# A change to a kernel

A Trainium2 kernel in Tile for eight cores. Each change is traced through the code before it is run; then its result is given, and at the end why.

## The inputs

From the reference program:

~~~python
D_MODEL = 1024
BATCH = 1
SEQ = 1024
DEPTH = 2
CTX_LEN = 256
GRID_W = 64
ROPE_BASE = 10000.0
Q_BLOCK = 128
RMS_EPS = 1e-6
LN_EPS = 1e-5
A_WIDTH = 512
A_KERNEL = 31
B_HEADS = 4
B_HEAD_DIM = 64
B_V_DIM = 2 * B_HEAD_DIM
B_QK_COLS = B_HEADS * 2 * B_HEAD_DIM
B_WIDTH = B_HEADS * B_V_DIM
AB_IN = 2 * A_WIDTH + 2 * B_QK_COLS + B_WIDTH
AB_OUT = A_WIDTH + B_WIDTH
C_HEADS = 16
C_NOPE = 64
C_ROPE = 32
C_V = 64
C_Q_RANK = 768
C_KV_RANK = 256
C_IN = C_Q_RANK + C_KV_RANK + C_ROPE
FFN_HIDDEN = 2816
FFN_KERNEL = 3
N_EVEN = (DEPTH + 1) // 2
N_ODD = DEPTH // 2
kernel_name = 'hybrid_conv_diffattn_mla_dit_trunk'
_drawn_inputs = setup_float32
def setup_float32(seed: int = 0) -> dict:
    key = jax.random.key(0)
    ks = iter(jax.random.split(key, 40))
    def nrm(shape, scale):
        return jax.random.normal(next(ks), shape, jnp.float32) * scale
    def gain(shape):
        return 1.0 + nrm(shape, 0.05)
    D = D_MODEL
    F = FFN_HIDDEN
    return {
        'x': nrm((BATCH, SEQ, D), 1.0),
        'c': nrm((BATCH, D), 1.0),
        'ctx': nrm((BATCH, CTX_LEN, D), 1.0),
        'c_ctx': nrm((D,), 1.0),
        'ada_w': nrm((DEPTH, D, 6 * D), 0.5 * D ** -0.5),
        'ada_b': nrm((DEPTH, 6 * D), 0.02),
        'norm_mix_pre': gain((DEPTH, D)),
        'norm_mix_post': gain((DEPTH, D)),
        'norm_ffn_pre': gain((DEPTH, D)),
        'norm_ffn_post': gain((DEPTH, D)),
        'ffn_w_up': nrm((DEPTH, D, 2 * F), D ** -0.5),
        'ffn_conv_w': nrm((DEPTH, FFN_KERNEL, F), FFN_KERNEL ** -0.5),
        'ffn_conv_b': nrm((DEPTH, F), 0.02),
        'ffn_w_down': nrm((DEPTH, F, D), F ** -0.5),
        'ab_w_in': nrm((N_EVEN, D, AB_IN), D ** -0.5),
        'a_conv_w': nrm((N_EVEN, A_KERNEL, A_WIDTH), A_KERNEL ** -0.5),
        'a_conv_b': nrm((N_EVEN, A_WIDTH), 0.02),
        'a_ln_g': gain((N_EVEN, A_WIDTH)),
        'a_ln_b': nrm((N_EVEN, A_WIDTH), 0.02),
        'b_lambda': nrm((N_EVEN, 4, B_HEAD_DIM), 0.1),
        'b_subln': gain((N_EVEN, B_V_DIM)),
        'ab_w_out': nrm((N_EVEN, AB_OUT, D), AB_OUT ** -0.5),
        'c_w_in': nrm((N_ODD, D, C_IN), D ** -0.5),
        'c_q_norm': gain((N_ODD, C_Q_RANK)),
        'c_kv_norm': gain((N_ODD, C_KV_RANK)),
        'c_w_uq': nrm((N_ODD, C_Q_RANK, C_HEADS * (C_NOPE + C_ROPE)), C_Q_RANK ** -0.5),
        'c_w_ukv': nrm((N_ODD, C_KV_RANK, C_HEADS * (C_NOPE + C_V)), C_KV_RANK ** -0.5),
        'c_w_out': nrm((N_ODD, C_HEADS * C_V, D), (C_HEADS * C_V) ** -0.5),
    }
def setup_float32(seed=0):
    import zlib
    import numpy as np
    out = dict(_drawn_inputs(seed))
    spreads = {}
    factors = {'norm_mix_pre': 3.671,
     'norm_ffn_post': 2.856,
     'ffn_conv_b': 7.992,
     'a_conv_b': 7.653,
     'a_ln_g': 5.226,
     'a_ln_b': 8.0,
     'b_lambda': 7.274,
     'b_subln': 3.791,
     'c_q_norm': 8.0,
     'c_kv_norm': 3.805}
    for name, (base, spread) in spreads.items():
        noise = np.random.default_rng([zlib.crc32(name.encode()), seed]).standard_normal(out[name].shape)
        drawn = base * np.exp(spread * noise) if base else spread * noise
        out[name] = jnp.asarray(drawn.astype(out[name].dtype))
    for name, factor in factors.items():
        out[name] = (out[name] * factor).astype(out[name].dtype)
    return out
def setup_inputs():
    return {k: jnp.asarray(v).astype(jnp.bfloat16) for k, v in setup_float32(0).items()}
~~~

## The kernel

This version passes the check below. Parts that the changes do not touch are left out, as marked.

~~~python
import numpy as np
import concourse.bass as bass
import concourse.tile as tile
from concourse import mybir
from concourse.libnrt import PhysicalAddress
from concourse.replica_groups import get_dma_mask_from_physical, logical_to_physical_core_id
BF = mybir.dt.bfloat16
F32 = mybir.dt.float32
HF = mybir.dt.float16
ACTF = mybir.ActivationFunctionType
ALU = mybir.AluOpType
AX = mybir.AxisListType
P = 128
GROUPS = [list(range(8))]
RMS_EPS = 1e-6
LN_EPS = 1e-5
LAMBDA_INIT = 0.2
def input_shard_spec():
    return {}
def rope_tables(dim, pos_rows, pos_cols):
    half = dim // 4
    inv = 10000.0 ** (-np.arange(half, dtype=np.float64) / half)
    ar = inv[:, None] * pos_rows[None, :]
    ac = inv[:, None] * pos_cols[None, :]
    ang = np.concatenate([ar, ar, ac, ac], axis=0)
    return np.cos(ang).astype(np.float32), np.sin(ang).astype(np.float32)
def rot_matrix(dim):
    half = dim // 4
    m = np.zeros((dim, dim), np.float32)
    for base in (0, dim // 2):
        for i in range(half):
            m[base + half + i, base + i] = -1.0
            m[base + i, base + half + i] = 1.0
    return m
def kernel(tc, ins, outs):
# ... lines 36 to 42 left out
    t1 = np.tile(np.stack([cos1, sin1], 1).reshape(32, 2, 8, 128).transpose(2, 0, 1, 3), (1, 4, 1, 1))
# ... lines 44 to 56 left out
def body(tc, nc, ins, out, pid, tab0, tab1, cst, emt, es):
# ... lines 58 to 60 left out
    uid = [0]
    def nm(s):
        uid[0] += 1
        return f"{s}_{uid[0]}"
    def ps_mm():
        return pp.tile([P, 512], F32, tag="mm", bufs=3, name=nm("mm"))
    def ps_mx():
        return pp.tile([P, 512], F32, tag="mx", bufs=2, name=nm("mx"))
    def ps_o():
        return pp.tile([P, 512], F32, tag="o", bufs=2, name=nm("o"))
    def ps_t(dt=F32):
        return pp.tile([P, 512] if dt == F32 else [P, 1024], dt, tag="t", bufs=1, name=nm("t"))
    WS = 4224
    def wslot():
        return wp.tile([P, WS], BF, tag="w", name=nm("w"))
    def wslot2():
        return wqp.tile([P, WS], BF, tag="w2", bufs=3, name=nm("v"))
    def act(o, i, f, **k):
        nc.scalar.activation(o, i, f, **k)
    def tables(name):
        tc.keep_in_program_order(nc.scalar.preload_act_table_set(name))
    LNEXP, SILU = "natural_log_exp_and_others", "silu_and_others"
    tables(LNEXP)
    pin = tc.keep_in_program_order
    def coll(outt, send, pattern, key):
        with tc.collective(replica_groups=GROUPS, shared_outs=[outt], sems=1) as cc:
            (recv,) = cc.sems
            kw = {key: pattern}
            inc = cc.remote_dma_broadcast_einops(outt, send, remote_sem=recv, **kw)
            cc.wait_inc(recv, 16, acquire=[outt])
    cstf = cp.tile([P, 384], F32, name="cstf")
    nc.scalar.dma_start(out=cstf[:], in_=cst[:])
    cstb = cp.tile([P, 384], BF, name="cstb")
    nc.vector.tensor_copy(cstb[:], cstf[:])
    cst16 = cp.tile([P, 384], HF, name="cst16")
    nc.vector.tensor_copy(cst16[:], cstf[:])
    ident = cstb[:, 0:128]
    ident16 = cst16[:, 0:128]
    identf = cstf[:, 0:128]
    rot0 = cst16[:, 128:256]
    rot1 = cst16[:, 256:384]
    ones = cp.tile([P, 128], BF, name="ones")
    nc.vector.memset(ones[:], 1.0)
    eps_r = cp.tile([P, 1], F32, name="eps_r")
    nc.vector.memset(eps_r[:], RMS_EPS)
    onesf = cp.tile([P, 128], F32, name="onesf")
    nc.vector.memset(onesf[:], 1.0)
    crow = cp.tile([2, 128], BF, name="crow")
    nc.sync.dma_start(out=crow[0:1, :], in_=ins["c"][:, bass.ds(pid * 128, 128)])
    nc.sync.dma_start(out=crow[1:2, :], in_=ins["c_ctx"][bass.ds(pid * 128, 128)].unsqueeze(0))
    vrow = cp.tile([P, 5, 128], BF, name="vrow")
    nc.vector.memset(vrow[:], 0.0)
    lrow = cp.tile([16, 64], BF, name="lrow")
    VOFF = {}
    def vload(eng, key, t, r, src, n):
        eng.dma_start(out=vrow[r:r + n, t, :], in_=src)
        VOFF[key] = t * 128 + r
    vload(nc.scalar, "ada_b", 0, 0, ins["ada_b"][:, :].rearrange("l (a b) -> (l a) b", b=128), 96)
    vload(nc.scalar, "mix_pre", 0, 96, ins["norm_mix_pre"][:, :].rearrange("l (a b) -> (l a) b", b=128), 16)
    vload(nc.scalar, "mix_post", 0, 112, ins["norm_mix_post"][:, :].rearrange("l (a b) -> (l a) b", b=128), 16)
    def ada_src(l, c0, n):
        return ins["ada_w"][l, bass.ds(pid * 128, 128), c0:c0 + n]
    edge = cp.tile([P, 2], F32, name="edge")
    nc.gpsimd.dma_start(out=vrow[0:1, 4, 0:64], in_=ins["a_conv_b"][:, bass.ds(pid * 64, 64)])
# ... lines 125 to 147 left out
    MS = {mybir.EngineType.Activation, mybir.EngineType.DVE, mybir.EngineType.SP, mybir.EngineType.Pool}
# ... lines 149 to 151 left out
    xres = cp.tile([P, 8, C0], F32, name="xres")
    xa = pa.tile([P, 1024], BF, name="xa")
    xb = pa.tile([38, 1024], BF, name="xb")
# ... lines 155 to 158 left out
    win = pa.tile([P, 8, 384], BF, name="win")
    wsrc = ins["ab_w_in"][0].rearrange("(k p) n -> p k n", p=128)
    adasA = cp.tile([P, 32], F32, name="adasA")
# ... lines 162 to 164 left out
    cT = cp.tile([P, 2], BF, name="cT")
    pt = ps_t(BF)
    nc.tensor.transpose(pt[:, 0:2], crow[:, :], ident[0:2, 0:2])
    csig = cp.tile([P, 2], F32, name="csig")
# ... lines 169 to 174 left out
    M0, M1 = mods
    def ada_mm(ps, tiles):
        for j, w in enumerate(tiles):
            nc.tensor.matmul(ps[:, 2 * j:2 * j + 2], lhsT=w, rhs=cT[:], start=True, stop=True)
    def ada_post(raw, lms, key):
        n = 16 * len(lms)
        tot = cp.tile([P, n], F32, name=f"adat{key}")
        nc.vector.tensor_reduce(tot[:], raw[:].rearrange("p r f -> p f r"), axis=AX.X, op=ALU.add)
        for j, (l, m) in enumerate(lms):
            mod = cp.tile([P, 8, 2], F32, name=f"mod{l}{m}")
            nc.vector.tensor_tensor(mod[:], tot[:, 16 * j:16 * j + 16].rearrange("p (a v) -> p a v", v=2),
                                    vcol("ada_b", l * 48 + m * 8, 8).unsqueeze(2).to_broadcast([P, 8, 2]), op=ALU.add)
            if m in (0, 3):
                mods[l]["b1" if m == 0 else "b2"] = mod
            else:
                nme, g, plus = {1: ("s1", "mix_pre", 1.0), 2: ("g1", "mix_post", 0.0), 4: ("s2", "ffn_pre", 1.0), 5: ("g2", "ffn_post", 0.0)}[m]
                t = cp.tile([P, 8, 2], F32, name=f"{nme}_{l}")
                nc.vector.scalar_tensor_tensor(t[:], mod[:], plus, vcol(g, l * 8, 8).unsqueeze(2).to_broadcast([P, 8, 2]), op0=ALU.add, op1=ALU.mult)
                mods[l][nme] = t
    ps = ps_o()
    ada_mm(ps, [adaA[:, j * 128:(j + 1) * 128] for j in range(16)])
    rawA = cp.tile([P, 8, 32], F32, name="rawA")
    ssq = pa.tile([P, 2], F32, name="ssq")
    nc.vector.memset(ssq[:, 1:2], 1.0)
    rst = pa.tile([P, 2], F32, name="rst")
    xn = pa.tile([P, 1024], HF, name="xn")
    xnc = pa.tile([32, 1024], HF, name="xnc")
    hsend = pa.tile([P, 8, 160], HF, name="hsend")
    hx = [pa.tile([P, 8, 4, 160], HF, name=f"hx{i}") for i in range(2)]
    hc = pa.tile([P, 8, 256], HF, name="hc")
# ... lines 205 to 208 left out
    act(rst[:], rst[:], ACTF.Exp, scale=-0.5)
    nc.vector.tensor_scalar(xn[:], xa[:], rst[:, 0:1], None, op0=ALU.mult)
    nc.vector.tensor_scalar(xnc[:], xb[0:32], rst[0:32, 1:2], None, op0=ALU.mult)
    nc.vector.tensor_copy(adasA[:], ps[:, 0:32])
    ptx = pp.tile([P, 1024], HF, tag="mm", bufs=3, name="ptx")
    ptc = pp.tile([P, 1024], HF, tag="mm", bufs=3, name="ptc")
# ... lines 215 to 218 left out
    vT = cp.tile([P, 544], F32, name="vT")
    pt0 = ps_o()
    nc.tensor.matmul(pt0[:, 0:128], lhsT=vrow[:, 0, :], rhs=ident, start=True, stop=True)
    nc.vector.tensor_copy(vT[:, 0:128], pt0[:, 0:128])
    pt0 = ps_o()
    pin(nc.tensor.matmul(pt0[:, 0:32], lhsT=vrow[0:32, 4, :], rhs=ident[0:32, 0:32], start=True, stop=True))
    nc.vector.tensor_copy(vT[:, 512:544], pt0[:, 0:32])
    for i in range(2):
        ks = slice(4 * i, 4 * i + 4)
        nc.vector.tensor_copy(hsend[:, ks, 0:128], ptx[:].rearrange("p (k t) -> p k t", t=128)[:, ks])
        act(hsend[:, ks, 128:160], ptc[:, 0:256].rearrange("p (k t) -> p k t", t=32)[:, ks], ACTF.Copy)
# ... lines 230 to 236 left out
    rope = pa.tile([P, 2, 1024], HF, name="rope")
# ... lines 238 to 243 left out
    more_vloads()
    def xh(c0, n, k):
        if c0 == 0 and n == 256:
            return hx[k // 4][:, :, k % 4, 128:160]
        if c0 < 256:
            return hc[:, k, c0:c0 + n]
        r = (c0 - 256) // 128
        h = hx[k // 4]
        return h[:, r, k % 4, 0:128] if n == 128 else h[:, r:r + n // 128, k % 4, 0:128]
    def vcol(key, i=0, n=1):
        o = VOFF[key] + i
        return vT[:, o:o + n]
    wx = pa.tile([P, 8, 384], HF, name="wx")
    wc = pa.tile([P, 8, 384], HF, name="wc")
    b1b = pa.tile([P, 8, 2], HF, name="b1b")
# ... lines 259 to 268 left out
    qab = pb.tile([P, 2, 2], F32, name="qab")
    qsc = pb.tile([P, 1], F32, name="qsc")
    nc.vector.memset(qsc[0:64], 0.125)
    nc.vector.memset(qsc[64:128], 1.0)
    nc.vector.tensor_scalar(qab[:, 0, :], pbias[:, 0:2], qsc[:], None, op0=ALU.mult)
    nc.vector.tensor_copy(qab[:, 1, :], pbias[:, 2:4])
    vbias = pa.tile([P, 2, 128], F32, name="vbias")
    pvb = ps_o()
    for v in range(2):
        for k in range(8):
# ... lines 279 to 281 left out
    diag = pb.tile([P, 31, 128], HF, name="diag")
    for t in range(31):
        nc.gpsimd.tensor_scalar(diag[:, t, :], ident16, vcol("acw", t), 1.0, op0=ALU.mult, op1=ALU.mult)
    segs = [(256, 512, wx, 0), (768, 512, wx, 0), (0, 256, wc, 1)]
    u = pb.tile([P, 700], HF, name="u")
    nc.vector.memset(u[:], 0.0)
    for c0, n, w, v in segs:
        ps = ps_mm()
        for k in range(8):
            nc.tensor.matmul(ps[:, 0:n], lhsT=w[:, k, 256:384], rhs=xh(c0, n, k), start=(k == 0), stop=(k == 7))
        gp = ps
        sg = pa.tile([64, 512], F32, tag="sg", bufs=2, name=nm("sg"))
        act(sg[:, 0:n], gp[64:128, 0:n], ACTF.Sigmoid, bias=qab[64:128, 1, v:v + 1])
        def glu(dst, a, b):
            nc.vector.scalar_tensor_tensor(dst, gp[0:64, a:b], qab[0:64, 1, v:v + 1], sg[:, a:b], op0=ALU.add, op1=ALU.mult)
        if c0 == 0:
            glu(u[0:64, 557:557 + 143], 0, 143)
            glu(u[64:128, 542:542 + 143], 113, 256)
        elif c0 == 256:
            glu(u[0:64, 15:527], 0, 512)
            glu(u[64:128, 0:15], 497, 512)
# ... lines 303 to 306 left out
    qT = pb.tile([P, 1280], HF, name="qT")
    kT = pb.tile([P, 1280], HF, name="kT")
# ... lines 309 to 311 left out
    for c0, n, w, v in segs:
        ps = ps_mm()
# ... lines 314 to 318 left out
        else:
            raw = pa.tile([P, 512], HF, tag="raw", bufs=2, name=nm("raw"))
# ... lines 321 to 323 left out
            ta = pa.tile([P, 512], F32, tag="ta", bufs=2, name=nm("ta"))
            tb = pa.tile([P, 512], F32, tag="tb", bufs=2, name=nm("tb"))
# ... lines 326 to 331 left out
    usend = pb.tile([64, 8, C0], HF, name="usend")
    osend = pb.tile([P, 8, C0], HF, name="osend")
# ... lines 334 to 338 left out
    def conv_taps(n):
        for ps, c0, w, t in taps[:n]:
            nc.tensor.matmul(ps[:, 0:w], lhsT=diag[:, t, :], rhs=u[:, c0 + t:c0 + t + w], start=(t == 0), stop=(t == 30))
        del taps[:n]
    def conv_out():
        for h in range(2):
            act(usend[:, 4 * h:4 * h + 4, 133:165], conv_c_ps[64 * h:64 * h + 64, 0:128].rearrange("p (a b) -> p a b", b=32),
                ACTF.Identity, bias=acb[64 * h:64 * h + 64])
            act(usend[:, 4 * h:4 * h + 4, 2:130], conv_x_ps[64 * h:64 * h + 64, :].rearrange("p (a b) -> p a b", b=128),
                ACTF.Identity, bias=acb[64 * h:64 * h + 64])
    def halos(t):
        nc.gpsimd.tensor_copy(t[:, 1:8, 0:2], t[:, 0:7, 128:130])
        nc.gpsimd.tensor_copy(t[:, 0:7, 130:132], t[:, 1:8, 2:4])
        nc.gpsimd.tensor_copy(t[:, 1:8, 132:133], t[:, 0:7, 164:165])
        nc.gpsimd.tensor_copy(t[:, 0:7, 165:166], t[:, 1:8, 133:134])
    def interleave(*gens):
        gens = [g for g in gens if g is not None]
        while gens:
            for g in list(gens):
                if next(g, 1) == 1:
                    gens.remove(g)
    def g_rowmax(pool, qsl, ksl, rp, qt_n, chunks, qcol0, dst_row, first=False):
        nch = len(chunks)
        nms = []
        for qi in range(qt_n):
            pmx = pool.tile([P, 3], F32, tag="pm", bufs=4, name=nm("pm"))
            nmx = pool.tile([P, 1], HF, tag="nmx", bufs=8, name=nm("nmx"))
# ... lines 366 to 380 left out
    def pipeline(blocks, rm, ex, pv, before=(), extra={}):
# ... lines 382 to 396 left out
    CH = [(0, 512), (512, 512), (1024, 256)]
    def g_exp0(qcol0, qt_n, kts, bi):
        eT = eTs[bi % 2]
        nq = qt_n * 128
        for kt in range(kts):
            ps = ps_mm()
            nc.tensor.matmul(ps[:, 0:nq], lhsT=kT[:, kt * 128:(kt + 1) * 128], rhs=qT[:, qcol0:qcol0 + nq], start=True, stop=True)
            act(eT[:, kt, 0:nq], ps[:, 0:nq], ACTF.Exp)
            yield 0
    def rm0(qcol0, qt_n, kts):
        return g_rowmax(pb, qT, kT, 64, qt_n, CH if kts == 10 else [(0, 256)], qcol0, qT[64:65, qcol0:qcol0 + qt_n * 128])
    def g_pv0(qcol0, qt_n, kts, bi):
        eT = eTs[bi % 2]
        for qi in range(qt_n):
# ... lines 411 to 417 left out
            on = pb.tile([P, 128], HF, tag="on", bufs=3, name=nm("on"))
# ... lines 419 to 428 left out
    eTs = [pb.tile([P, 10, 512], HF, tag="eT", bufs=2, name=nm("eT")) for _ in range(2)]
    urecv = pb.tile([64, 8, C0], HF, name="urecv")
    adasB = pb.tile([P, 160], F32, name="adasB")
    rawB = pb.tile([P, 8, 160], F32, name="rawB")
    def ada_b():
        psB = ps_o()
        ada_mm(psB, adaB)
        nc.vector.tensor_copy(adasB[:], psB[:, 0:160])
        coll(rawB[:], adasB[:], "R p f -> S p R f", "repeat")
    adaB = []
    def gate(w, src):
        nc.gpsimd.tensor_copy(w[0:1, 0:1], src)
    for l, c0, n in ((0, 2048, 4096), (1, 0, 3072), (1, 3072, 3072)):
# ... lines 442 to 445 left out
    rz0 = pb.tile([P, 10], F32, name="rz0")
    BL0 = [(256, 2, 10), (512, 4, 10), (1024, 2, 10), (0, 2, 2)]
    va = pb.tile([P, 10, 129], HF, name="va")
# ... lines 449 to 451 left out
    def g_v():
        for i in range(10):
            w, v = (wc, 1) if i < 2 else (wx, 0)
            ps = ps_mx()
            for k in range(8):
                nc.tensor.matmul(ps[:, 0:128], lhsT=xh(i * 128, 128, k), rhs=w[:, k, 128:256], start=(k == 0), stop=(k == 7))
            nc.vector.tensor_tensor(va[:, i, 0:128], ps[:, 0:128], vbias[:, v, :], op=ALU.add)
            yield 0
    def g_taps():
        while taps:
            conv_taps(6)
            yield 0
# ... lines 464 to 468 left out
    pt = ps_t(BF)
# ... lines 470 to 472 left out
    pt = ps_t(BF)
# ... lines 474 to 484 left out
    lT = cp.tile([64, 16], F32, name="lT")
    pt = ps_t(BF)
    nc.tensor.transpose(pt[0:64, 0:16], lrow[:, :], ident[0:16, 0:16])
    nc.vector.tensor_copy(lT[:], pt[0:64, 0:16])
    pa_cm.__exit__(None, None, None)
    wq_cm = tc.sbuf_pool(name="wq", bufs=3, side="right", reuse_waits="tile")
    wqp = es.enter_context(wq_cm)
    pm_cm = tc.sbuf_pool(name="pm", bufs=1, reuse_waits="tile")
    pm = pm_cm.__enter__()
    lamt = cp.tile([P, 4, 64], BF, name="lamt")
    nc.sync.dma_start(out=lamt[:], in_=ins["b_lambda"][:, :, :].to_broadcast([P, 4, 64]))
    lamp = cp.tile([P, 2, 64], F32, name="lamp")
    pin(nc.vector.tensor_tensor(lamp[:], lamt[:, 0:4:2, :], lamt[:, 1:4:2, :], op=ALU.mult))
    lams = cp.tile([P, 2], F32, name="lams")
    nc.vector.tensor_reduce(lams[:], lamp[:], axis=AX.X, op=ALU.add)
    act(lams[:], lams[:], ACTF.Exp)
    nlam = cp.tile([P, 1], F32, name="nlam")
    nc.vector.tensor_tensor(nlam[:], lams[:, 1:2], lams[:, 0:1], op=ALU.subtract)
    nc.vector.tensor_scalar(nlam[:], nlam[:], -LAMBDA_INIT, None, op0=ALU.add)
    sub8 = cp.tile([P, 1], F32, name="sub8")
    nc.vector.tensor_scalar(sub8[:], vcol("subln"), 1.0 - LAMBDA_INIT, None, op0=ALU.mult)
    yaT = pm.tile([P, 4, C0], HF, name="yaT")
    usq = pm.tile([64, 8, C0], BF, name="usq")
    mu = pm.tile([64, C0], F32, name="mu")
    var = pm.tile([64, C0], F32, name="var")
    un = pm.tile([64, 8, C0], F32, name="un")
# ... lines 511 to 535 left out
    interleave(g_pv0(*BL0[3], 3))
    halos(osend)
    orecv = pb.tile([P, 8, C0], HF, name="orecv")
    coll(orecv[:], osend[:], "R p S f -> S p R f", "rearrange")
    ada_post(rawB, [(0, m) for m in range(2, 6)] + [(1, m) for m in range(6)], "B")
    tables(SILU)
    for r in range(8):
        act(yaT[64 * (r % 2):64 * (r % 2) + 64, r // 2, :], un[:, r, :], ACTF.Silu, scale=lT[:, r:r + 1], bias=lT[:, 8 + r:9 + r])
    tables(LNEXP)
    def load_rows(src, kts, n, per, g=None, alt=()):
        tiles = []
        for a in range(0, kts, per):
            m = min(per, kts - a)
            w = wslot2() if a // per in alt else wslot()
            v = w[:, 0:m * n].rearrange("p (k n) -> p k n", n=n)
            if g is not None:
                gate(w, g)
            nc.sync.dma_start(out=v, in_=src[:, a:a + m, :])
            tiles.append(v)
        return lambda k: tiles[k // per][:, k % per, :]
    def load_up(l, order, g):
        src = ins["ffn_w_up"][l].rearrange("(k p) n -> p k n", p=128)
        ch = {}
        for c in range(6):
            n = 512 if c < 5 else 256
            for s in (1, 0):
                i = 2 * c + 1 - s
                w = wslot2() if i in order else wslot()
                v = w[:, 0:8 * n].rearrange("p (k n) -> p k n", n=n)
                if i < len(g) and g[i] is not None:
                    gate(w, g[i])
                nc.sync.dma_start(out=v, in_=src[:, :, s * 2816 + c * 512:s * 2816 + c * 512 + n])
                ch[(c, s)] = v
        return lambda s, j, k: ch[(j // 4, s)][:, k, (j % 4) * 128:(j % 4) * 128 + 128]
    def load_down(l, alt):
        return load_rows(ins["ffn_w_down"][l].rearrange("(k p) n -> p k n", p=128), 22, 1024, 4, alt=alt)
    wo0 = load_rows(ins["ab_w_out"][0].rearrange("(k p) n -> p k n", p=128), 8, 1024, 4, g=rawA[0:1, 0, 0:1])
    def rstd_from(pool, ps, C, inv_n):
        r = pool.tile([P, C], F32, tag="rstd", bufs=2, name=nm("rstd"))
        act(r[:], ps, ACTF.Ln, scale=inv_n, bias=eps_r[:])
        act(r[:], r[:], ACTF.Exp, scale=-0.5)
        return r
    GRP = ((0, 2), (2, 4), (4, 6))
    PGRP = ((6, 7), (7, 8))
    def warm(src, n):
        ps = ps_o()
        w = src.shape[-1]
        for _ in range(n):
            nc.tensor.matmul(ps[:, 0:w], lhsT=ones[:], rhs=src, start=True, stop=True)
    def post_norm(pool, C, segs_, mm_emit, g, resid):
        yg = pool.tile([P, 8, C], F32, tag="yg", name=nm("yg"))
        sq = pool.tile([P, 8, C], BF, tag="sq", bufs=2, name=nm("sq"))
        st = ps_t()
        def stat(m):
            nc.tensor.matmul(st[:, 0:C], lhsT=ones[:], rhs=sq[:, m, :], start=(m == 0), stop=(m == 7))
        for m in range(8):
            ps = mm_emit(m)
            act(sq[:, m, :], ps, ACTF.Square)
            for a, b, v in segs_:
                nc.vector.tensor_scalar(yg[:, m, a:b], ps[:, a:b], g[:, m, v:v + 1], None, op0=ALU.mult)
            if m:
                stat(m - 1)
        stat(7)
        warm(sq[:, 5:8, :].rearrange("p a c -> p (a c)"), 8)
        r = rstd_from(pool, st[:, 0:C], C, 1.0 / 1024)
        sq2 = pool.tile([P, 8, C], BF, tag="sq", bufs=2, name=nm("sq"))
        st2 = ps_mx()
        for grp, e in ((GRP, nc.vector), (PGRP, nc.gpsimd)):
            for a, b in grp:
                e.tensor_tensor(yg[:, a:b, :], yg[:, a:b, :], r[:].unsqueeze(1).to_broadcast([P, b - a, C]), op=ALU.mult)
                e.tensor_tensor(resid[:, a:b, :], resid[:, a:b, :], yg[:, a:b, :], op=ALU.add)
        for i, (a, b) in enumerate(GRP + PGRP):
            act(sq2[:, a:b, :], resid[:, a:b, :], ACTF.Square)
            for m in range(a, b):
                nc.tensor.matmul(st2[:, 0:C], lhsT=ones[:], rhs=sq2[:, m, :], start=(m == 0), stop=(m == 7))
        warm(sq2[:, 5:8, :].rearrange("p a c -> p (a c)"), 6)
        return st2
    def pre_norm(pool, C, segs_, s, b_, resid, h, st2, masks=()):
        r = rstd_from(pool, st2[:, 0:C], C, 1.0 / 1024)
        t = pool.tile([P, 8, C], F32, tag="yg", name=nm("pn"))
        for a, b in ((0, 2), (2, 4), (4, 6), (6, 8)):
            nc.vector.tensor_tensor(t[:, a:b, :], resid[:, a:b, :], r[:].unsqueeze(1).to_broadcast([P, b - a, C]), op=ALU.mult)
            for k in range(a, b):
                c, d, v = segs_[0]
                act(h[:, k, c:d], t[:, k, c:d], ACTF.Identity, scale=s[:, k, v:v + 1], bias=b_[:, k, v:v + 1])
            for c, d, v in segs_[1:]:
                nc.vector.tensor_tensor(t[:, a:b, c:d], t[:, a:b, c:d], s[:, a:b, v:v + 1].to_broadcast([P, b - a, d - c]), op=ALU.mult)
                nc.vector.tensor_tensor(h[:, a:b, c:d], t[:, a:b, c:d], b_[:, a:b, v:v + 1].to_broadcast([P, b - a, d - c]), op=ALU.add)
            for (c, d), ec in masks:
                nc.vector.tensor_tensor(h[:, a:b, c:d], h[:, a:b, c:d], edge[:, ec:ec + 1].unsqueeze(2).to_broadcast([P, b - a, d - c]), op=ALU.mult)
    def ffn_up(pool, l, C, h, g_out, up):
        cw, cb = f"cw{l}", l * 22
        tables(SILU)
        for j in range(22):
            ps = ps_mm() if j % 5 in (0, 2, 4) else ps_mx()
            for s in (1, 0):
                for k in range(8):
                    nc.tensor.matmul(ps[:, s * 256:s * 256 + C], lhsT=up(s, j, k), rhs=h[:, k, :], start=(k == 0), stop=(k == 7))
            gt = ps[:, 256:256 + C]
            a = pool.tile([P, C - 2], F32, tag="cva", bufs=3, name=nm("cva"))
            act(a[:], gt[:, 1:C - 1], ACTF.Identity, scale=vcol(cw, 22 + j), bias=vcol("cb", cb + j))
            nc.vector.scalar_tensor_tensor(a[:], gt[:, 0:C - 2], vcol(cw, j), a[:], op0=ALU.mult, op1=ALU.add)
            nc.vector.scalar_tensor_tensor(a[:], gt[:, 2:C], vcol(cw, 44 + j), a[:], op0=ALU.mult, op1=ALU.add)
            act(a[:], a[:], ACTF.Silu)
            nc.vector.tensor_tensor(g_out[:, j, :], ps[:, 1:C - 1], a[:], op=ALU.mult)
        tables(LNEXP)
    accs = [ps_mm() for _ in range(3)]
    def acc0(m):
        return accs[m // 3][:, (m % 3) * C0:(m % 3) * C0 + C0]
    for m in range(8):
        for k in range(4):
            nc.tensor.matmul(acc0(m), lhsT=wo0(k)[:, m * 128:(m + 1) * 128], rhs=yaT[:, k, :], start=(k == 0 and m % 3 == 0), stop=False)
    yd = pm.tile([P, 4, C0], F32, name="yd")
    ydq = pm.tile([P, 4, C0], BF, name="ydq")
    rs = pm.tile([P, 4, C0], F32, name="rs")
    ybT = pm.tile([P, 4, C0], HF, name="ybT")
    for hh in range(2):
        sl = slice(2 * hh, 2 * hh + 2)
        nc.vector.scalar_tensor_tensor(yd[:, sl], orecv[:, 4 * hh + 1:4 * hh + 4:2, :], nlam[:], orecv[:, 4 * hh:4 * hh + 3:2, :], op0=ALU.mult, op1=ALU.add)
        act(ydq[:, sl], yd[:, sl], ACTF.Square)
        st = ps_mx()
        nc.tensor.matmul(st[:, 0:2 * C0], lhsT=ones[:], rhs=ydq[:, sl, :].rearrange("p a b -> p (a b)"), start=True, stop=True)
        rsl = rs[:, sl, :].rearrange("p a b -> p (a b)")
        act(rsl, st[:, 0:2 * C0], ACTF.Ln, scale=1.0 / 128, bias=eps_r[:])
        act(rsl, rsl, ACTF.Exp, scale=-0.5)
        nc.vector.scalar_tensor_tensor(ybT[:, sl], yd[:, sl], sub8[:], rs[:, sl], op0=ALU.mult, op1=ALU.mult)
    SEG0 = [(0, 132, 0), (132, 166, 1)]
    def mm_out0(m):
        if m % 3 == 0:
            for m2 in range(m, min(m + 3, 8)):
                for k in range(4, 8):
                    nc.tensor.matmul(acc0(m2), lhsT=wo0(k)[:, m2 * 128:(m2 + 1) * 128], rhs=ybT[:, k - 4, :], start=False, stop=(k == 7 and m2 in (2, 5, 7)))
        return acc0(m)
    st2 = post_norm(pm, C0, SEG0, mm_out0, M0["g1"], xres)
    up0 = load_up(0, (2, 3, 4), [rawA[0:1, 0, 0:1]] * 5 + [rawB[0:1, 0, 0:1]] * 3)
    h0 = cp.tile([P, 8, C0], HF, name="h0")
    pre_norm(pm, C0, SEG0, M0["s2"], M0["b2"], xres, h0, st2, masks=(((0, 2), 0), ((130, 132), 1), ((132, 133), 0), ((165, 166), 1)))
    pm_cm.__exit__(None, None, None)
    pb_cm.__exit__(None, None, None)
    p2_cm = tc.sbuf_pool(name="p2", bufs=1)
    p2 = p2_cm.__enter__()
    G0 = C0 - 2
    hid0 = p2.tile([P, 22, G0], BF, name="hid0")
    ffn_up(p2, 0, C0, h0, hid0, up0)
    dn0 = load_down(0, (0, 1, 2))
    def mm_dn0(m):
        ps = ps_o()
        for k in range(22):
            nc.tensor.matmul(ps[:, 0:G0], lhsT=dn0(k)[:, m * 128:(m + 1) * 128], rhs=hid0[:, k, :], start=(k == 0), stop=(k == 21))
        return ps[:, 0:G0]
    SEGG = [(0, 132, 0), (132, 164, 1)]
    st2 = post_norm(p2, G0, SEGG, mm_dn0, M0["g2"], xres[:, :, 1:165])
    h1 = p2.tile([P, 8, G0], HF, name="h1")
    pre_norm(p2, G0, SEGG, M1["s1"], M1["b1"], xres[:, :, 1:165], h1, st2)
    XS, CS = slice(1, 129), slice(132, 164)
    ci_w = load_rows(ins["c_w_in"][0].rearrange("(k p) n -> p k n", p=128), 8, 1056, 4)
    wqd = load_rows(ins["c_w_uq"][0].rearrange("(k p) n -> p k n", p=128), 6, 1536, 2)
    wkvd = p2.tile([P, 2, 2, 128], BF, name="wkvd")
# ... lines 694 to 698 left out
    rp1 = p2.tile([P, 2, 128], F32, name="rp1")
    nc.sync.dma_start(out=rp1[:], in_=tab1[bass.ds(pid, 1), :, :, :].rearrange("a p c t -> (a p) c t"))
    cosb, sinb = rp1[:, 0, :], rp1[:, 1, :]
    qn8 = p2.tile([P, 6], F32, name="qn8")
    nc.vector.tensor_scalar(qn8[:], vcol("qn", 0, 6), 0.125, None, op0=ALU.mult)
    wqn = p2.tile([P, 6, 16, 64], HF, name="wqn")
    wqr = p2.tile([P, 6, 16, 32], HF, name="wqp")
# ... lines 706 to 709 left out
    wkv = p2.tile([P, 2, 2, 128], HF, name="wkv")
# ... lines 711 to 713 left out
    cqq = p2.tile([P, 6, 128], BF, name="cqq")
    stq = ps_t()
    cq = p2.tile([P, 6, 128], HF, name="cq")
    def qcol(j):
        return qps[j // 4][:, (j % 4) * 128:(j % 4) * 128 + 128]
# ... lines 719 to 731 left out
    latq = p2.tile([P, 2, G0], BF, name="latq")
# ... lines 733 to 739 left out
    for j in range(2):
        nc.tensor.matmul(stk[:, 0:G0], lhsT=ones[:], rhs=latq[:, j, :], start=(j == 0), stop=(j == 1))
    rk = rstd_from(p2, stk[:, 0:G0], G0, 1.0 / 256)
    rq2 = p2.tile([P, 2, 128], F32, name="rq2")
    lats = p2.tile([P, 3, 160], HF, name="lats")
    nc.gpsimd.memset(lats[:, 2, :], 0.0)
    kraw = p2.tile([P, 128], HF, name="kraw")
# ... lines 747 to 749 left out
    act(lats[64:96, 2, 128:160], kps[64:96, CS], ACTF.Copy)
    pr = ps_o()
    nc.tensor.matmul(pr[64:96, 0:128], lhsT=rot1[64:96, 64:96], rhs=kraw[64:96, :], start=True, stop=True)
    kta = p2.tile([P, 128], F32, name="kta")
    ktb = p2.tile([P, 128], F32, name="ktb")
    nc.vector.tensor_tensor(kta[64:96, :], kps[64:96, XS], cosb[64:96], op=ALU.mult)
    nc.vector.tensor_tensor(ktb[64:96, :], pr[64:96, 0:128], sinb[64:96], op=ALU.mult)
    nc.vector.tensor_tensor(lats[64:96, 2, 0:128], kta[64:96, :], ktb[64:96, :], op=ALU.add)
    lat = p2.tile([P, 8, 480], HF, name="lat")
    coll(lat[:], lats[:].rearrange("p j t -> p (j t)"), "R p f -> S p R f", "repeat")
    latv = lat[:].rearrange("p r (j t) -> p j r t", j=3)
    qsend = p2.tile([96, 8, 2, 128], HF, name="qsend")
    pps = ps_mm()
    for g in range(4):
        for k in range(6):
            nc.tensor.matmul(pps[:, g * 128:(g + 1) * 128], lhsT=wqr[:, k, 4 * g:4 * g + 4, :].rearrange("p h c -> p (h c)"), rhs=cq[:, k, :], start=(k == 0), stop=(k == 5))
    nc.vector.tensor_tensor(rq2[:], rp1[:], rq[:].unsqueeze(1).to_broadcast([P, 2, 128]), op=ALU.mult)
    qraw = p2.tile([P, 512], HF, name="qraw")
    act(qraw[:], pps[:], ACTF.Copy)
    ppv = pps[:].rearrange("p (g t) -> p g t", t=128)
    qa = p2.tile([P, 4, 128], F32, name="qa")
    nc.vector.tensor_tensor(qa[:], ppv, rq2[:, 0:1, :].to_broadcast([P, 4, 128]), op=ALU.mult)
    qb = p2.tile([P, 4, 128], F32, name="qb")
    qpe = p2.tile([P, 4, 128], HF, name="qpe")
    for b in range(2):
        ps = ps_mm()
# ... lines 776 to 793 left out
    qq = p2.tile([P, 2, 1024], HF, name="qq")
    nc.gpsimd.memset(qq[96:128, :, :], 0.0)
    coll(qq[0:96].rearrange("p h (r t) -> p h r t", t=128), qsend[:], "R p S h t -> S p h R t", "rearrange")
    kk = [p2.tile([P, 1280], HF, name=f"kk{i}") for i in range(2)]
# ... lines 798 to 801 left out
    kev = []
    for c0, r0, rn in ((0, 0, 3), (480, 3, 3), (960, 6, 2)):
        ps = ps_mm()
        n = rn * 160
        for j in range(2):
            nc.tensor.matmul(ps[:, 0:n], lhsT=wkv[:, j, 0, :], rhs=latv[:, j, r0:r0 + rn, :], start=(j == 0), stop=(j == 1))
        kev.append((ps, c0, n))
    for e, (ps, c0, n) in enumerate(kev):
        if e == 1:
            act(kk[0][0:64, c0:c0 + n], ps[0:64, 0:n], ACTF.Copy)
        else:
            nc.vector.tensor_copy(kk[0][0:64, c0:c0 + n], ps[0:64, 0:n])
    for ps, c0, n in kev:
        act(kk[1][0:64, c0:c0 + n], ps[64:128, 0:n], ACTF.Copy)
    v1 = p2.tile([P, 10, 2, 65], HF, name="v1")
    nc.gpsimd.memset(v1[:, :, :, 64:65], 1.0)
    latf = p2.tile([P, 2, 1280], HF, name="latf")
    nc.gpsimd.tensor_copy(latf[:].rearrange("p j (r t) -> p j r t", r=8), latv[:, 0:2])
    nc.gpsimd.tensor_copy(kk[1][64:96, :].rearrange("p (r t) -> p r t", r=8), latv[64:96, 2])
    SC1 = 8.0 * 96.0 ** -0.5
    o1send = p2.tile([P, 8, 130], HF, name="o1send")
    nc.gpsimd.memset(o1send[:, 0:1, 0:1], 0.0)
    nc.gpsimd.memset(o1send[:, 7:8, 129:130], 0.0)
    on1 = p2.tile([P, 8, 128], HF, name="on1")
    eTq = [p2.tile([P, 10, 512], HF, name="eTq"), wqn[:].rearrange("p k h c -> p (k h c)")[:, 0:5120].rearrange("p (k q) -> p k q", k=10)]
    BL1 = [(0, 0, 1), (0, 128, 2), (0, 384, 3), (0, 768, 2), (1, 0, 3), (1, 384, 2), (1, 640, 2), (1, 896, 1)]
    rz1 = p2.tile([P, 16], F32, name="rz1")
    F, LAT = 1950.0, 0.19
# ... lines 830 to 834 left out
    def on(eng, after, dur):
        clk[eng] = max(clk[eng], after + LAT) + dur
        return clk[eng]
    def take(r, until):
        ring[r].pop(0)
        ring[r].append(until + 0.16)
    def it_rm(b, qi, ci):
# ... lines 842 to 844 left out
        def go(s):
            ps = ps_t() if ci == 2 else ps_mx()
            pin(nc.tensor.matmul(ps[:, 0:kn], lhsT=qq[:, i, q0 + qi * 128:q0 + (qi + 1) * 128], rhs=kk[i][:, k0:k0 + kn], start=True, stop=True))
            if ci == 0:
                pms[b, qi] = p2.tile([P, 3], F32, tag="pm", bufs=4, name=nm("pm"))
            nc.vector.reduce_max(pms[b, qi][:, ci:ci + 1], ps[:, 0:kn], axis=AX.X)
            e = s + kn / F
            take(r, on("DVE", e, 0.07 + kn / 970.0))
            if ci == 2:
                nmx = p2.tile([P, 1], HF, tag="nmx", bufs=12, name=nm("nmx"))
                nc.vector.tensor_reduce(nmx[:], pms[b, qi][:], axis=AX.X, op=ALU.max, negate=True)
                nms[b, qi] = nmx
                clk["DVE"] += 0.07
                nmx_at[b] = clk["DVE"] + 0.6
            return e
        return (lambda: ring[r][0]), go
    def it_row(b):
        i, q0, nq = BL1[b]
        def go(s):
            pr = ps_t()
            for qi in range(nq):
                pin(nc.tensor.matmul(pr[:, qi * 128:(qi + 1) * 128], lhsT=nms[b, qi][:].to_broadcast([P, 128]), rhs=ident16, start=True, stop=True))
            act(qq[96:97, i, q0:q0 + nq * 128], pr[96:97, 0:nq * 128], ACTF.Copy)
            e = s + 0.065 * nq
            row_at[b] = on("ACT", e, 0.05 + nq * 0.107) + 0.3
            take("t", row_at[b] - 0.16)
            return e
        return (lambda: max(nmx_at[b], ring["t"][0]) if (b, nq - 1) in nms else 1e9), go
# ... lines 873 to 876 left out
        def go(s):
            ps = ps_mm()
            pin(nc.tensor.matmul(ps[:, 0:n], lhsT=kk[i][:, kt * 128:(kt + 1) * 128], rhs=qq[:, i, q0:q0 + n], start=True, stop=True))
            act(eT[:, kt, 0:n], ps[:, 0:n], ACTF.Exp, scale=SC1)
            e = s + n / F
            x = on("ACT", e, 0.05 + n / 1200.0)
            take("mm", x)
            ex_at[b] = (kt, x + LAT)
            return e
# ... lines 886 to 913 left out
    def go_tr(s):
        t, po, _ = tr.pop(0)
        pin(nc.tensor.matmul(po[:, 128:256], lhsT=on1[:, t, :], rhs=ident16, start=True, stop=True))
        nc.vector.tensor_copy(o1send[:, t, 1:129], po[:, 128:256])
        on("DVE", s + 0.07, 0.2)
        return s + 0.07
    def it_v1(kt):
        def go(s):
            ps = ps_o()
            for j in range(2):
                pin(nc.tensor.matmul(ps[:, 0:128], lhsT=latf[:, j, kt * 128:(kt + 1) * 128], rhs=wkv[:, j, 1, :], start=(j == 0), stop=(j == 1)))
            act(v1[:, kt, :, 0:64], ps[:, 0:128].rearrange("p (h c) -> p h c", c=64), ACTF.Copy)
            x = on("ACT", s + 0.2, 0.16)
            take("o", x)
            if kt == 9:
                v1_at[0] = x + LAT
            return s + 0.2
        return (lambda: ring["o"][0]), go
# ... lines 932 to 940 left out
    while any(streams) or tr:
        best = None
        if tr:
            best = (max(clk["PE"], tr[0][2]), -1)
        for k, st in enumerate(streams):
            if st:
                at = max(clk["PE"], st[0][0]())
                if best is None or at < best[0] - 1e-6:
                    best = (at, k)
        at, k = best
# ... lines 951 to 953 left out
    nc.gpsimd.tensor_copy(o1send[:, 0:7, 129:130], o1send[:, 1:8, 1:2])
    o1 = p2.tile([P, 8, 130], HF, name="o1")
    coll(o1[:], o1send[:], "R p S f -> S p R f", "rearrange")
    C1 = 130
    def mm_out1(m):
        ps = ps_o()
        for k in range(8):
            nc.tensor.matmul(ps[:, 0:C1], lhsT=wo1(k)[:, m * 128:(m + 1) * 128], rhs=o1[:, k, :], start=(k == 0), stop=(k == 7))
        return ps[:, 0:C1]
    x1 = xres[:, :, 1:131]
    SEG1 = [(0, C1, 0)]
    st2 = post_norm(p2, C1, SEG1, mm_out1, M1["g1"], x1)
    up1 = load_up(1, (5, 6, 7), [qq[0:1, 0, 0:1]] * 8)
    h2 = cp.tile([P, 8, C1], HF, name="h2")
    pre_norm(p2, C1, SEG1, M1["s2"], M1["b2"], x1, h2, st2, masks=(((0, 1), 0), ((129, 130), 1)))
    p2_cm.__exit__(None, None, None)
    p3 = es.enter_context(tc.sbuf_pool(name="p3", bufs=1))
    xtok = p3.tile([P, 1024], F32, name="xtok")
    grow = p3.tile([P, 1024], F32, name="grow")
    hid1 = p3.tile([P, 22, 128], BF, name="hid1")
    falls = [p3.tile([P, 8, 256], BF, name=f"fall{i}") for i in range(4)]
    for f in falls:
        nc.gpsimd.memset(f[:], 0.0)
    ffn_up(p3, 1, C1, h2, hid1, up1)
    dn1 = load_down(1, (2, 3, 4))
    for q in range(2):
        pt = ps_t()
        for k in range(4):
            nc.tensor.transpose(pt[:, k * 128:(k + 1) * 128], xres[:, 4 * q + k, 2:130], identf)
        nc.vector.tensor_copy(xtok[:, q * 512:(q + 1) * 512], pt[:])
        pt = ps_t()
        for k in range(4):
            dg = p3.tile([P, 128], F32, tag="dg", bufs=2, name=nm("dg"))
            nc.vector.tensor_scalar(dg[:], identf, M1["g2"][:, 4 * q + k, 0:1], None, op0=ALU.mult)
            nc.tensor.matmul(pt[:, k * 128:(k + 1) * 128], lhsT=onesf[:], rhs=dg[:], start=True, stop=True)
        nc.vector.tensor_copy(grow[:, q * 512:(q + 1) * 512], pt[:])
    yg = p3.tile([P, 1024], F32, name="ygf")
    fs = p3.tile([P, 2], F32, name="fs")
    fb = p3.tile([P, 1], F32, name="fb")
    fr = p3.tile([P, 1], F32, name="fr")
    for q in range(2):
        sl = slice(q * 512, (q + 1) * 512)
        ps = ps_o()
        for k in range(22):
            nc.tensor.matmul(ps[:], lhsT=hid1[:, k, :], rhs=dn1(k)[:, sl], start=(k == 0), stop=(k == 21))
        junk = p3.tile([P, 512], BF, tag="fj", bufs=2, name=nm("fj"))
        act(junk[:], ps[:], ACTF.Square, accum_out=fs[:, q:q + 1])
        nc.vector.tensor_tensor(yg[:, sl], ps[:], grow[:, sl], op=ALU.mult)
        if q == 0:
            nc.vector.tensor_scalar(fb[:], fs[:, 0:1], 1.0 / 1024, RMS_EPS, op0=ALU.mult, op1=ALU.add)
    act(fr[:], fs[:, 1:2], ACTF.Ln, scale=1.0 / 1024, bias=fb[:])
    act(fr[:], fr[:], ACTF.Exp, scale=-0.5)
    NP = 4
    W = 1024 // NP
    fins = [p3.tile([P, W], BF, name=f"fin{i}") for i in range(NP)]
# ... lines 1009 to 1027 left out
~~~

## The check

Each version is built for the chip and then run in the instruction-level simulator with its race detector on. The run must end, and the outputs must be finite and agree with the reference within bounds. A version can fail by a data race, a semaphore race, a deadlock, NaN or inf, wrong values, a read of memory that it has not written, or a refusal by the build. The simulator fills memory that was never written with NaN and refuses most reads of bytes that still belong to an earlier tile. Tile gives a tile its slot at its first write; tiles of one tag take their slots in the order in which the code first writes them, while other ready work may be reordered; a deadlock over slots is found when the kernel is built.

## Change 1, to the kernel above

~~~diff
--- before.py
+++ after.py
@@ -105,6 +105,11 @@
     nc.vector.memset(eps_r[:], RMS_EPS)
     onesf = cp.tile([P, 128], F32, name="onesf")
     nc.vector.memset(onesf[:], 1.0)
+    def warm(src, n):
+        ps = ps_o()
+        w = src.shape[-1]
+        for _ in range(n):
+            pin(nc.tensor.matmul(ps[:, 0:w], lhsT=ones[:], rhs=src, start=True, stop=True))
     crow = cp.tile([2, 128], BF, name="crow")
     nc.sync.dma_start(out=crow[0:1, :], in_=ins["c"][:, bass.ds(pid * 128, 128)])
     nc.sync.dma_start(out=crow[1:2, :], in_=ins["c_ctx"][bass.ds(pid * 128, 128)].unsqueeze(0))
@@ -223,6 +228,7 @@
     pt0 = ps_o()
     pin(nc.tensor.matmul(pt0[:, 0:32], lhsT=vrow[0:32, 4, :], rhs=ident[0:32, 0:32], start=True, stop=True))
     nc.vector.tensor_copy(vT[:, 512:544], pt0[:, 0:32])
+    warm(cst16[:], 20)
     for i in range(2):
         ks = slice(4 * i, 4 * i + 4)
         nc.vector.tensor_copy(hsend[:, ks, 0:128], ptx[:].rearrange("p (k t) -> p k t", t=128)[:, ks])
@@ -285,11 +291,12 @@
     segs = [(256, 512, wx, 0), (768, 512, wx, 0), (0, 256, wc, 1)]
     u = pb.tile([P, 700], HF, name="u")
     nc.vector.memset(u[:], 0.0)
-    for c0, n, w, v in segs:
-        ps = ps_mm()
-        for k in range(8):
-            nc.tensor.matmul(ps[:, 0:n], lhsT=w[:, k, 256:384], rhs=xh(c0, n, k), start=(k == 0), stop=(k == 7))
-        gp = ps
+    gps = [ps_mm() for _ in segs]
+    for kh in range(2):
+        for gp, (c0, n, w, v) in zip(gps, segs):
+            for k in range(4 * kh, 4 * kh + 4):
+                nc.tensor.matmul(gp[:, 0:n], lhsT=w[:, k, 256:384], rhs=xh(c0, n, k), start=(k == 0), stop=(k == 7))
+    for gp, (c0, n, w, v) in zip(gps, segs):
         sg = pa.tile([64, 512], F32, tag="sg", bufs=2, name=nm("sg"))
         act(sg[:, 0:n], gp[64:128, 0:n], ACTF.Sigmoid, bias=qab[64:128, 1, v:v + 1])
         def glu(dst, a, b):
@@ -537,6 +544,7 @@
     halos(osend)
     orecv = pb.tile([P, 8, C0], HF, name="orecv")
     coll(orecv[:], osend[:], "R p S f -> S p R f", "rearrange")
+    warm(osend[:, 0:3, :].rearrange("p a c -> p (a c)"), 9)
     ada_post(rawB, [(0, m) for m in range(2, 6)] + [(1, m) for m in range(6)], "B")
     tables(SILU)
     for r in range(8):
@@ -577,11 +585,6 @@
         return r
     GRP = ((0, 2), (2, 4), (4, 6))
     PGRP = ((6, 7), (7, 8))
-    def warm(src, n):
-        ps = ps_o()
-        w = src.shape[-1]
-        for _ in range(n):
-            nc.tensor.matmul(ps[:, 0:w], lhsT=ones[:], rhs=src, start=True, stop=True)
     def post_norm(pool, C, segs_, mm_emit, g, resid):
         yg = pool.tile([P, 8, C], F32, tag="yg", name=nm("yg"))
         sq = pool.tile([P, 8, C], BF, tag="sq", bufs=2, name=nm("sq"))
@@ -596,7 +599,7 @@
             if m:
                 stat(m - 1)
         stat(7)
-        warm(sq[:, 5:8, :].rearrange("p a c -> p (a c)"), 8)
+        warm(sq[:, 5:8, :].rearrange("p a c -> p (a c)"), 14)
         r = rstd_from(pool, st[:, 0:C], C, 1.0 / 1024)
         sq2 = pool.tile([P, 8, C], BF, tag="sq", bufs=2, name=nm("sq"))
         st2 = ps_mx()
@@ -608,7 +611,7 @@
             act(sq2[:, a:b, :], resid[:, a:b, :], ACTF.Square)
             for m in range(a, b):
                 nc.tensor.matmul(st2[:, 0:C], lhsT=ones[:], rhs=sq2[:, m, :], start=(m == 0), stop=(m == 7))
-        warm(sq2[:, 5:8, :].rearrange("p a c -> p (a c)"), 6)
+        warm(sq2[:, 5:8, :].rearrange("p a c -> p (a c)"), 10)
         return st2
     def pre_norm(pool, C, segs_, s, b_, resid, h, st2, masks=()):
         r = rstd_from(pool, st2[:, 0:C], C, 1.0 / 1024)
@@ -645,6 +648,7 @@
     for m in range(8):
         for k in range(4):
             nc.tensor.matmul(acc0(m), lhsT=wo0(k)[:, m * 128:(m + 1) * 128], rhs=yaT[:, k, :], start=(k == 0 and m % 3 == 0), stop=False)
+    warm(yaT[:, 0:3, :].rearrange("p a c -> p (a c)"), 6)
     yd = pm.tile([P, 4, C0], F32, name="yd")
     ydq = pm.tile([P, 4, C0], BF, name="ydq")
     rs = pm.tile([P, 4, C0], F32, name="rs")
@@ -658,6 +662,7 @@
         rsl = rs[:, sl, :].rearrange("p a b -> p (a b)")
         act(rsl, st[:, 0:2 * C0], ACTF.Ln, scale=1.0 / 128, bias=eps_r[:])
         act(rsl, rsl, ACTF.Exp, scale=-0.5)
+        warm(yaT[:, 0:3, :].rearrange("p a c -> p (a c)"), 3)
         nc.vector.scalar_tensor_tensor(ybT[:, sl], yd[:, sl], sub8[:], rs[:, sl], op0=ALU.mult, op1=ALU.mult)
     SEG0 = [(0, 132, 0), (132, 166, 1)]
     def mm_out0(m):
@@ -672,10 +677,12 @@
     pre_norm(pm, C0, SEG0, M0["s2"], M0["b2"], xres, h0, st2, masks=(((0, 2), 0), ((130, 132), 1), ((132, 133), 0), ((165, 166), 1)))
     pm_cm.__exit__(None, None, None)
     pb_cm.__exit__(None, None, None)
+    prp = es.enter_context(tc.sbuf_pool(name="prp", bufs=1))
     p2_cm = tc.sbuf_pool(name="p2", bufs=1)
     p2 = p2_cm.__enter__()
     G0 = C0 - 2
-    hid0 = p2.tile([P, 22, G0], BF, name="hid0")
+    hid0b = p2.tile([P, 3840], BF, name="hid0")
+    hid0 = hid0b[:, 0:22 * G0].rearrange("p (j t) -> p j t", t=G0)
     ffn_up(p2, 0, C0, h0, hid0, up0)
     dn0 = load_down(0, (0, 1, 2))
     def mm_dn0(m):
@@ -755,7 +762,7 @@
     nc.vector.tensor_tensor(kta[64:96, :], kps[64:96, XS], cosb[64:96], op=ALU.mult)
     nc.vector.tensor_tensor(ktb[64:96, :], pr[64:96, 0:128], sinb[64:96], op=ALU.mult)
     nc.vector.tensor_tensor(lats[64:96, 2, 0:128], kta[64:96, :], ktb[64:96, :], op=ALU.add)
-    lat = p2.tile([P, 8, 480], HF, name="lat")
+    lat = hid0b[:].bitcast(HF).rearrange("p (r c) -> p r c", r=8)
     coll(lat[:], lats[:].rearrange("p j t -> p (j t)"), "R p f -> S p R f", "repeat")
     latv = lat[:].rearrange("p r (j t) -> p j r t", j=3)
     qsend = p2.tile([96, 8, 2, 128], HF, name="qsend")
@@ -813,6 +820,7 @@
             nc.vector.tensor_copy(kk[0][0:64, c0:c0 + n], ps[0:64, 0:n])
     for ps, c0, n in kev:
         act(kk[1][0:64, c0:c0 + n], ps[64:128, 0:n], ACTF.Copy)
+    warm(lat[:, 0, :], 8)
     v1 = p2.tile([P, 10, 2, 65], HF, name="v1")
     nc.gpsimd.memset(v1[:, :, :, 64:65], 1.0)
     latf = p2.tile([P, 2, 1280], HF, name="latf")
@@ -851,7 +859,7 @@
             e = s + kn / F
             take(r, on("DVE", e, 0.07 + kn / 970.0))
             if ci == 2:
-                nmx = p2.tile([P, 1], HF, tag="nmx", bufs=12, name=nm("nmx"))
+                nmx = p2.tile([P, 1], HF, tag="nmx", bufs=10, name=nm("nmx"))
                 nc.vector.tensor_reduce(nmx[:], pms[b, qi][:], axis=AX.X, op=ALU.max, negate=True)
                 nms[b, qi] = nmx
                 clk["DVE"] += 0.07
@@ -954,6 +962,16 @@
     nc.gpsimd.tensor_copy(o1send[:, 0:7, 129:130], o1send[:, 1:8, 1:2])
     o1 = p2.tile([P, 8, 130], HF, name="o1")
     coll(o1[:], o1send[:], "R p S f -> S p R f", "rearrange")
+    grow = prp.tile([P, 1024], F32, name="grow")
+    xtok = prp.tile([P, 1024], F32, name="xtok")
+    warm(eTq[0][:, 0, :], 4)
+    for q in range(2):
+        pt = ps_mx()
+        for k in range(4):
+            dg = prp.tile([P, 128], F32, tag="dg", bufs=2, name=nm("dg"))
+            nc.vector.tensor_scalar(dg[:], identf, M1["g2"][:, 4 * q + k, 0:1], None, op0=ALU.mult)
+            pin(nc.tensor.matmul(pt[:, k * 128:(k + 1) * 128], lhsT=onesf[:], rhs=dg[:], start=True, stop=True))
+        nc.vector.tensor_copy(grow[:, q * 512:(q + 1) * 512], pt[:])
     C1 = 130
     def mm_out1(m):
         ps = ps_o()
@@ -966,27 +984,19 @@
     up1 = load_up(1, (5, 6, 7), [qq[0:1, 0, 0:1]] * 8)
     h2 = cp.tile([P, 8, C1], HF, name="h2")
     pre_norm(p2, C1, SEG1, M1["s2"], M1["b2"], x1, h2, st2, masks=(((0, 1), 0), ((129, 130), 1)))
+    for q in range(2):
+        pt = ps_o()
+        for k in range(4):
+            pin(nc.tensor.transpose(pt[:, k * 128:(k + 1) * 128], xres[:, 4 * q + k, 2:130], identf))
+        nc.vector.tensor_copy(xtok[:, q * 512:(q + 1) * 512], pt[:])
     p2_cm.__exit__(None, None, None)
     p3 = es.enter_context(tc.sbuf_pool(name="p3", bufs=1))
-    xtok = p3.tile([P, 1024], F32, name="xtok")
-    grow = p3.tile([P, 1024], F32, name="grow")
     hid1 = p3.tile([P, 22, 128], BF, name="hid1")
     falls = [p3.tile([P, 8, 256], BF, name=f"fall{i}") for i in range(4)]
     for f in falls:
         nc.gpsimd.memset(f[:], 0.0)
     ffn_up(p3, 1, C1, h2, hid1, up1)
     dn1 = load_down(1, (2, 3, 4))
-    for q in range(2):
-        pt = ps_t()
-        for k in range(4):
-            nc.tensor.transpose(pt[:, k * 128:(k + 1) * 128], xres[:, 4 * q + k, 2:130], identf)
-        nc.vector.tensor_copy(xtok[:, q * 512:(q + 1) * 512], pt[:])
-        pt = ps_t()
-        for k in range(4):
-            dg = p3.tile([P, 128], F32, tag="dg", bufs=2, name=nm("dg"))
-            nc.vector.tensor_scalar(dg[:], identf, M1["g2"][:, 4 * q + k, 0:1], None, op0=ALU.mult)
-            nc.tensor.matmul(pt[:, k * 128:(k + 1) * 128], lhsT=onesf[:], rhs=dg[:], start=True, stop=True)
-        nc.vector.tensor_copy(grow[:, q * 512:(q + 1) * 512], pt[:])
     yg = p3.tile([P, 1024], F32, name="ygf")
     fs = p3.tile([P, 2], F32, name="fs")
     fb = p3.tile([P, 1], F32, name="fb")
~~~

### Trace

1. The hunks, in the diff's order.
 - `warm` moves up beside `onesf` and its matmuls become pinned; it uses tag "o" (2 slots).
 - `warm(cst16[:], 20)` after the `vT` copies: rhs [128, 384] fp16.
 - The gate projections now hold three `ps_mm` tiles at once (tag "mm", 3 slots), with k split 0..3 and 4..7.
 - `warm(osend[:, 0:3, :])`, 9 times, after the `orecv` collective.
 - `post_norm` counts go 8 to 14 and 6 to 10.
 - `warm(yaT[:, 0:3, :])`, 6 times, then 3 per `hh`.
 - New pool `prp` below `p2`; `hid0b` [128, 3840] with `hid0` as a view of it.
 - `lat` becomes a fp16 bitcast of `hid0b`.
 - `warm(lat[:, 0, :], 8)` after `kev`.
 - `nmx` goes from 12 to 10 slots.
 - `grow` and `xtok` move to `prp`; `warm(eTq[0][:, 0, :], 4)`; the `grow` matmuls move after the `o1` collective, in tag "mx".
 - The `xtok` transposes move after the last `pre_norm`, in tag "o"; the old block in `p3` goes.

2. Moved `warm`. It needs `ones`, `ps_o` and `pin`, all defined above it. Its PSUM tile is never read, so its slot is free after its last matmul. Each matmul has `start=True` in its own 2 KiB bank, so the bits cleared are in that bank only, by the zero-region rule of the Trainium skill's PSUM page. Widths: 384, 3*166 = 498, 3*164 = 492, 3*130 = 390, 480 and 512, all at most 512. The bf16 stationary with fp16 moving is also the pairing of `wo0(k)` with `yaT`. No width fault here.

3. First call. `cst16` is filled whole by `tensor_copy(cst16[:], cstf[:])`, and `cstf` by a full DMA. Tag "o" before it holds the `ada` tile, read by the `adasA` copy, and two `pt0` tiles, read by the `vT` copies. All readers are printed before the call and none needs the warm result. The slot wait ends.

4. Gate loop. Does holding three "mm" slots lock? First writes are gps[0], gps[1], gps[2] at k=0. The earlier holders `ptx` and `ptc` are read by the `hsend` copies, which precede the exchange that fills `hx`. At kh=0 the three tiles get k=0..3 with `start` only at k=0; at kh=1 k=4..7 with `stop` at 7. Each group has its own bank, so no `first_mm` clears another's bits. The later loop reads gps[0] with `segs[0]` and so on through `zip`; `glu` closes over `gp` and is called within the same trip. `sg` has two slots, released by the `glu` reads. No fourth "mm" tile is printed inside the loops. It closes.

5. `osend` and `yaT`. The collective already reads `osend[:]` whole, so the warm subset adds no unwritten byte. For `yaT`, r=0 writes partitions 0..63 of k=0, r=1 partitions 64..127 of k=0, and r=7 the upper half of k=3; columns 0..165 are all covered before the call. The three `accs` tiles stay open in "mm" while warm uses "o": separate banks.

6. `hid0b`. 22*164 = 3608 columns of 3840, and `hid0[:, j, :]` is fully written for j=0..21. `lat` is 8*480 = 3840 elements of 2 bytes, an exact fit. Question: can a peer write `lat` while this core still reads `hid0` in `mm_dn0`? The collective names `shared_outs=[outt]` and acquires the same AP, over the same tile, so the write-after-read is a dependency that Tile tracks, and collectives carry ready signals for their peers. `wqn`, viewed as `eTq[1]`, uses the same kind of alias. The collective fills all 3840 columns, and `lats` slot 2 is memset whole, so `lat[:, 0, :]` is written on 128 partitions at the warm call.

7. Space. While `p2` is open the change removes 7680 for `lat`, adds 464 to `hid0`, and adds 4096 + 4096 + 2*512 = 9216 in `prp`: about 2000 bytes more per partition. The total cannot be formed with tiles left out. `prp` is entered after `pb` exits and before `p2`, so `p2` still leaves first.

8. `nmx` at 10. An entry lives from the ci==2 reduction to its `it_row` matmul. Block sizes are 1,2,3,2,3,2,2,1, in all 16. In the model one qi costs DVE about 0.6 + 0.6 + 0.33 us, and the row is ready 0.6 us after `nmx_at`. If rows are taken as they become ready, about 4 are live. The stream lists are left out, so the exact bound is not visible, but nothing printed points to 11.

9. `grow` and `xtok`. `M1["g2"]`, `identf` and `onesf` are written long before. `dg` rotates two slots, each freed by its matmul. The transposes read `xres[:, :, 2:130]` after `post_norm` has updated 1..130; `pre_norm` only reads it. The names are bound before use at the end. It closes.

10. `warm(eTq[0][:, 0, :], 4)`. The operand is [128, 512] fp16: columns 0..511 of kt=0. Who writes them? The printed writer is `act(eT[:, kt, 0:n], ps[:, 0:n], ACTF.Exp, scale=SC1)`, with `qq[:, i, q0:q0 + n]` as its source. `BL1` gives nq = 1,2,3,2,3,2,2,1: q0 steps 0,128,384,768 and then 0,384,640,896 over 1024 queries. So n is 128, 256 or 384. The largest block writes columns 0..383.
 Columns 384..511 of kt=0, 256 bytes per partition, have no printed writer. Only the other buffer, the `wqn` view, is written whole as weights; `eTq[0]` is a fresh `p2` tile with no printed memset. Lines 830 to 834 and 873 to 876 are left out, so a fill there cannot be excluded, though none is shown.
 Can another read have needed these columns? PV can only use the nq*128 queries of a block, so the earlier code has no cause to fill them.
 `p2` lies over memory that `pb` and `pm` used, so those bytes hold either an earlier tile's data or NaN. The matmul streams all 512 columns, so it meets them whatever the schedule.

11. Weighing. The unwritten tail of `eTq[0]` is met on every schedule, at the first warm matmul after the `o1` collective; that the PSUM result is unused does not stop the operand read. The `nmx` cut and the 2000 bytes are only possible faults. The forecast is a refused read of bytes that `eTq[0]` never wrote, with NaN on the way as the second possibility.

Verdict before the run: it reads memory that it has not written, or goes out of bounds (chance of passing: 12 in 100).

### Result

The version read memory that it had not written, or went out of bounds.

~~~text
concourse.bass_interp.WorkerFailure: Worker process crashed during simulation: 1 (exit code 1), 2 (exit code 1), 3 (exit code 1), 4 (exit code 1), 5 (exit code 1), 6 (exit code 1), 7 (exit code 1), 8 (exit code 1)
Worker 1 raised RuntimeError: Attempt to read data for sbuf tensor eTq_2690 (id: 226) accessed memory that's potentially conflicting with
- hc_194 (line 209, id: 32)
(The other workers' errors are in this exception's `raised`, and on stderr.)
~~~

## Trying a fix

Step 10 found it. The message names `eTq_2690` meeting bytes of the earlier tile `hc_194`: the unwritten columns 384..511 read by `warm(eTq[0][:, 0, :], 4)`. A repair that keeps the width needs a source of 512 written columns; `on1[:, 0:4, :]` has them, since `go_tr` reads each `on1[:, t, :]` whole.

~~~diff
--- before.py
+++ after.py
@@ -965,5 +965,5 @@
     grow = prp.tile([P, 1024], F32, name="grow")
     xtok = prp.tile([P, 1024], F32, name="xtok")
-    warm(eTq[0][:, 0, :], 4)
+    warm(on1[:, 0:4, :].rearrange("p a c -> p (a c)"), 4)
     for q in range(2):
         pt = ps_mx()
~~~

The new operand is [128, 512] fp16, contiguous, and written before the transposes that fill `o1send`, so the same four pinned matmuls meet no stale bytes. Slots, pools and space stay as in the version that built and ran this far. The risk is a later fault that the stop hid, in the moved `grow` and `xtok` blocks or in the last exchange; their operands and slots trace clean, so a pass is likely. Chance of passing: 88 in 100.

The patched version passed the check.

The message names the two tiles but no columns: the range 384..511 comes from step 10, and the line that sets `n` from `BL1` is among those left out. The run confirms that `on1[:, 0:4, :]` is written where the warm matmuls read it; its writers are in left-out lines, so the try inferred this from `go_tr`. The patched version was not run on a chip. The patch cures the bad read and keeps four matmuls of 512 columns, giving up only `eTq[0]` as their source. The `nmx` cut and the alias of `lat` passed with the rest; no run tested either alone.

## Why change 1 failed

By the check's text, most reads of bytes that still belong to an earlier tile are refused. A matmul's operand is read in full even where the matmul's result is unused. Before the change no printed line read the tail of `eTq[0]`; PV needs only the queries of a block.

On a chip the likely effect is nil (not run): the warm PSUM tile is never read, and its later users start their groups with `start=True`, which by the Trainium skill's PSUM page overwrites the outputs.

The trace in hindsight. Step 10 decided it, with the block widths from `BL1` against the operand's width.

One step is false, without bearing on the verdict. Step 8 says that the row is ready 0.6 us after `nmx_at`; the code sets `nmx_at[b] = clk["DVE"] + 0.6` and `it_row` is ready at `max(nmx_at[b], ring["t"][0])`, so the 0.6 us is counted from the DVE clock and is already inside `nmx_at`. Step 10 is incomplete where it names only `pb` and `pm` as earlier users of the bytes: the message names `hc`, a tile of `pa`.

Step 8 rested on a guess, the `nmx` lifetime under left-out stream lines; the patched version keeps 10 slots and passed, which settles that doubt for the check. Step 7's unformed space total is settled likewise, since the kernel built. Step 6's alias of `lat` on `hid0b` also stands in the patched version. Step 10's caveat about a fill in left-out lines is settled by the refused read.

To carry over. When a change adds a dummy matmul over an existing scratch tile, compare the operand's column range with the widest range that tile's writers reach over all blocks, not with the tile's declared shape.
